# A change to a kernel

A Trainium2 kernel in raw Bass. Each change is traced through the code before it is run; then its result is given, and at the end why.

## The inputs

From the reference program:

~~~python
D_MODEL = 1024
BATCH = 1
SEQ = 128
DEPTH = 1
DEC_BATCH = 1
DEC_SEQ = 512
PAST_LEN = 128
GRID_W = 64
H_A = 8
D_HA = 64
W_A = H_A * D_HA
WIN_H = 8
WIN_W = 16
QB_W = 16
BAND_W = 2 * WIN_W
H_B = 4
D_K = 128
D_V = 128
W_B = H_B * D_V
CONV_K = 5
CHUNK = 64
ROPE_BASE = 10000.0
N_GROUPS = 4
EXP_PER_GROUP = 8
N_EXPERTS = N_GROUPS * EXP_PER_GROUP
TOP_K = 2
D_FF_E = 256
EPS = 1e-6
IN_WIDTH = 3 * W_A + 2 * H_B * D_K + 2 * W_B + 4 * H_B + 2 * D_MODEL
kernel_name = "hybrid_na_gdn_hmoe_diffusion_step"
~~~

The reference program's inputs, by name, type and shape:

~~~text
x_prompt: float32 [1, 128, 1024]
x_sample: float32 [1, 512, 1024]
c: float32 [1, 1024]
cache_attn_k: float32 [1, 1, 128, 8, 64]
cache_attn_v: float32 [1, 1, 128, 8, 64]
state_delta_fwd: float32 [1, 1, 4, 128, 128]
state_delta_bwd: float32 [1, 1, 4, 128, 128]
c_ctx: float32 [1024]
norm1_w: float32 [1, 1024]
norm2_w: float32 [1, 1024]
w_mod: float32 [1, 1024, 6144]
b_mod: float32 [1, 6144]
w_in: float32 [1, 1024, 5648]
conv_w: float32 [1, 5, 1536]
a_log: float32 [1, 2, 4]
dt_bias: float32 [1, 2, 4]
q_norm_w: float32 [1, 64]
k_norm_w: float32 [1, 64]
rpb: float32 [1, 8, 15, 31]
o_norm_w: float32 [1, 128]
w_proj_a: float32 [1, 512, 1024]
w_proj_b: float32 [1, 512, 1024]
w_out: float32 [1, 1024, 1024]
w_router_g: float32 [1, 1024, 4]
b_router_g: float32 [1, 4]
w_router_e: float32 [1, 1024, 32]
b_router_e: float32 [1, 32]
w_exp_gate: float32 [1, 32, 1024, 256]
w_exp_up: float32 [1, 32, 1024, 256]
w_exp_down: float32 [1, 32, 256, 1024]
~~~

## The kernel

This version passes the check below. Parts that the changes do not touch are left out, as marked.

~~~python
from contextlib import ExitStack
import numpy as np
import concourse.bass as bass
from concourse import mybir
F32 = mybir.dt.float32
I32 = mybir.dt.int32
BF16 = mybir.dt.bfloat16
ALU = mybir.AluOpType
ACT = mybir.ActivationFunctionType
AX_X = mybir.AxisListType.X
P = 128
D = 1024
KC = D // P
SEQ, DEC_SEQ, PAST = 128, 512, 128
TOK = SEQ + DEC_SEQ
T = TOK // P
GRID_W, ROWS = 64, DEC_SEQ // 64
H_A, D_HA, W_A = 8, 64, 512
# ... lines 19 to 24 left out
H_B, DK, W_B = 4, 128, 512
CONV_K = 5
LEVELS = [1, 2, 4, 8, 16, 32, 64]
# ... lines 28 to 34 left out
HALF = 512
# ... lines 36 to 41 left out
BLOCK = {name: n for n, name in enumerate(BLOCKS)}
RING = 3
# ... lines 44 to 50 stand in the diff
def constants():
    i = np.arange(P)
    up = (i[:, None] <= i[None, :]).astype(np.float32)
    low = up.T.copy()
    slow = (i[:, None] < i[None, :]).astype(np.float32)
# ... lines 56 to 63 stand in the diff
            b = i // n
            m = (b[None, :] % 2 == 1) & (b[:, None] == b[None, :] - 1)
            lv.append((m if d == 0 else m.T).astype(np.float32))
    return c, np.concatenate(lv, axis=1)
def build(nc, t):
    with ExitStack() as ctx:
        arena = ctx.enter_context(nc.sbuf_tensor("arena", [P, 53000], F32))
        banks = [ctx.enter_context(nc.psum_tensor(f"bank{n}", [P, HALF], F32)) for n in range(8)]
# ... lines 72 to 75 left out
        top = [0]
        def cut(*shape):
            n = int(np.prod(shape))
            v = arena[:, top[0]:top[0] + n]
            top[0] += n
            assert top[0] <= 53000, top[0]
            if len(shape) == 2:
                v = v.rearrange("p (a b) -> p a b", a=shape[0])
            if len(shape) == 3:
                v = v.rearrange("p (a b c) -> p a b c", a=shape[0], b=shape[1])
            if len(shape) == 4:
                v = v.rearrange("p (a b c d) -> p a b c d", a=shape[0], b=shape[1], c=shape[2])
            return v
        const = cut(C_F32)
        ident, upper, lower = (const[:, o:o + P] for o in (C_IDENT, C_UP, C_LOW))
# ... lines 91 to 96 stand in the diff
        mod_row = cut(2, HALF)
        stat = cut(2, T)
# ... lines 99 to 103 left out
        oa_at = top[0]
        oaT = cut(H_A // 2, TOK)
        shared = top[0]
        shift_bc = cut(2, D)
        scale_bc = cut(2, D)
        low_end = top[0]
# ... lines 110 to 114 left out
        top[0] = low_end
# ... lines 116 to 118 left out
        top[0] = norm_end
# ... lines 120 to 133 left out
        top[0] = low_end
        o_acc = cut(T, W_B)
        phase_c = top[0]
        level_mask = cut(2 * len(LEVELS) * P // 2).bitcast(BF16).rearrange("p (d n c) -> p d n c", d=2, n=len(LEVELS))
        rope = cut(4, 2, 64)
# ... lines 139 to 141 left out
        gt = cut(12, 2 * T * H_B)
        qkstat = cut(T, 16)
        qkv = cut(T, 3 * W_B)
        kdT = cut(H_B, TOK)
        qdT = cut(H_B, TOK)
        phase_b = top[0]
        xc = cut(2, XC)
        yc = cut(2, YC)
        ys = cut(2, YC)
        sq_b = cut(2, 2 * W_B)
# ... lines 152 to 168 stand in the diff
        osq = cut(2, W_B)
        ostat = cut(T, 8)
        zs = cut(2, W_B)
# ... lines 172 to 198 left out
        end = top[0]
        top[0] = phase_c + 2 * 2 * D + 2 * W_B + T * 8 + 2 * W_B
        h2_tok = cut(2, D)
        top[0] = phase_c + 2 * 2 * D + 4 * W_B + T * 8 + H_B * TOK + 4 * HALF
        bmod_c = cut(8, HALF)
        norm_c = cut(D)
        top[0] = end
# ... lines 206 to 209 left out
        rows_in = [shift_bc[:, 0], shift_bc[:, 1], scale_bc[:, 0], scale_bc[:, 1]]
        rowsT = [flat(hT)[:, n * D:(n + 1) * D].rearrange("p (k n) -> p k n", k=KC) for n in range(2)]
# ... lines 212 to 225 stand in the diff
                  "eup_mm", "silu_done", "hid_ready", "hidT_mm", "hidT_ready", "down_mm", "acc_done", "y_ready",
# ... lines 227 to 234 stand in the diff
        for s in range(2):
            sem(f"v_scratch{s}")
# ... lines 237 to 248 left out
        S = sems
# ... lines 250 to 255 left out
        def read_by(name):
# ... lines 257 to 261 left out
            if name in ("qa", "ka", "va"):
                return S["proj_mm"], T * (("qa", "ka", "va").index(name) + 1)
            if name in ("qb", "kb", "vb"):
                return S["cm_mm"], 4 * (("qb", "kb", "vb").index(name) + 1)
            if name == "zb":
                return S["z_mm"], T
# ... lines 268 to 273 stand in the diff
                ins.then_inc(S[signal], 1)
                eng.wait_ge(S[signal], counts[signal])
            return step
        def barrier(eng, n):
            eng.drain().then_inc(S["phase"], 1)
            eng.wait_ge(S["phase"], 4 * n)
        tok0 = [i * P for i in range(T)]
        block = ctx.enter_context(nc.Block())
        @block.sync
        def _(sp):
            sp.dma_start(cT, t["cT"]).then_inc(S["c_in"], 16)
# ... lines 285 to 322 left out
        def _(pool):
# ... lines 324 to 326 left out
            pool.dma_start(const, t["const"]).then_inc(S["consts_in"], 16)
            pool.dma_start(rows, t["rows"]).then_inc(S["consts_in"], 16)
            pool.dma_start(bmod_a[0:2], t["bmod"][:, 0:4]).then_inc(S["consts_in"], 16)
            pool.dma_start(norm_a[0:2], t["norm_w"][:, 0]).then_inc(S["consts_in"], 16)
            for i in range(T):
                pool.dma_start(x_sb[:, i, :], t["x"][i]).then_inc(S[f"x_in{i}"], 16)
            pool.dma_start(kctx, t["kctx"]).then_inc(S["kv_ctx_in"], 16)
            pool.dma_start(vctx, t["vctx"]).then_inc(S["kv_ctx_in"], 16)
# ... lines 335 to 347 left out
            for m in range(N_CB):
# ... lines 349 to 354 left out
                if m == 3:
                    pool.dma_start(bias[:, 0], t["bias"][2].rearrange("p (h k) -> p h k", h=H_A)).then_inc(S["bias_in0"], 16)
            pool.wait_ge(S["k_out"], 32)
            barrier(pool, 1)
            pool.dma_start(level_mask, t["level_mask"].rearrange("p (d n c) -> p d n c", d=2, n=len(LEVELS))).then_inc(S["b_in"], 16)
            pool.dma_start(rope, t["rope"].rearrange("p (a b c) -> p a b c", a=4, b=2)).then_inc(S["b_in"], 16)
            pool.dma_start(conv_w, t["conv_w"].rearrange("p (a b) -> p a b", a=12)).then_inc(S["b_in"], 16)
            pool.dma_start(w_ab, t["w_ab"].rearrange("p (a b) -> p a b", a=KC)).then_inc(S["b_in"], 16)
# ... lines 363 to 400 stand in the diff
            pool.dma_start(w_router, t["w_router"].rearrange("p (a b) -> p a b", a=KC)).then_inc(S["b_in"], 16)
            for i in range(T):
# ... lines 403 to 405 left out
            pool.dma_start(payload, t["payload"].rearrange("p (r t n) -> p r t n", r=2, t=T)).then_inc(S["b_in"], 16)
            barrier(pool, 3)
            pool.wait_ge(S["table"], 16)
            pool.wait_ge(S["b_in"], 128)
# ... lines 410 to 439 left out
        def _(act):
# ... lines 441 to 443 left out
            act.wait_ge(S["c_in"], 16)
# ... lines 445 to 450 left out
            def norm_act(n, x):
# ... lines 452 to 458 left out
                act.wait_ge(S["pads"], 1)
# ... lines 460 to 475 left out
            for u in range(2 * T):
# ... lines 477 to 481 left out
                step(sc.activation(headstat[:, u % 2, 8:16], headstat[:, u % 2, 0:8], ACT.Sqrt, bias=eps_col,
                                   scale=1.0 / D_HA), "headstd")
# ... lines 484 to 533 left out
            for c in range(12):
# ... lines 535 to 537 left out
                else:
                    act.wait_ge(S["pads"], 2)
                step(sc.activation(xc[:, c % 2, 2:2 + SEQ], banks[2 * (c % 2) + 1][:, 0:SEQ], ACT.Copy))
                step(sc.activation(xc[:, c % 2, 4 + SEQ:4 + TOK], banks[2 * (c % 2)][:, :], ACT.Copy), "xc_ready")
# ... lines 542 to 544 left out
            for i in range(T):
# ... lines 546 to 549 left out
                step(sc.activation(sq_b[:, i % 2, :], qkv[:, i, 0:2 * W_B], ACT.Square), "sq_ready")
            act.wait_ge(S["qksum"], T)
            step(sc.activation(qkstat[:, :, 8:16], qkstat[:, :, 0:8], ACT.Sqrt, bias=eps_col), "qkstd")
            for i in range(T):
                for g in range(2):
# ... lines 555 to 583 stand in the diff
                    act.wait_ge(S["osum"], i - 1)
                step(sc.activation(osq[:, i % 2, :], o_acc[:, i, :], ACT.Square), "osq_ready")
            act.wait_ge(S["osum"], T)
            step(sc.activation(ostat[:, :, 4:8], ostat[:, :, 0:4], ACT.Sqrt, bias=eps_col, scale=1.0 / DK), "ostd")
            def ob_out(i):
                act.wait_ge(S["obT_mm"], i + 1)
                step(sc.activation(obT[:, :, tok0[i]:tok0[i] + P],
                                   banks[4 + i % 2][:, :].rearrange("p (a b) -> p a b", a=4), ACT.Copy), "obT_ready")
# ... lines 592 to 666 left out
        def _(dve):
# ... lines 668 to 671 left out
            dve.wait_ge(S["consts_in"], 64)
# ... lines 673 to 751 left out
            dve.wait_ge(S["b_in"], 64)
# ... lines 753 to 756 left out
            for d in range(2):
                g0 = gt[:, 0, d * T * H_B:(d + 1) * T * H_B].rearrange("p (t h) -> p t h", t=T)
                step(v.tensor_tensor(g0, a_by_dir[:, d], rows[:, R_DT + 4 * d:R_DT + 4 * d + 4].unsqueeze(1).to_broadcast([P, T, H_B]), ALU.add))
                step(v.tensor_copy(gt[:, 2, d * T * H_B:(d + 1) * T * H_B].rearrange("p (t h) -> p t h", t=T), b_by_dir[:, d]))
            step(v.scalar_tensor_tensor(gt[:, 1, :], gt[:, 0, :], -1.0, gt[:, 0, :], ALU.mult, ALU.max), "g_raw")
            dve.wait_ge(S["g_act"], 1)
            step(v.scalar_tensor_tensor(gt[:, 6, :], gt[:, 0, :], 0.0, gt[:, 6, :], ALU.max, ALU.add))
            for d in range(2):
                gd = gt[:, 0, d * T * H_B:(d + 1) * T * H_B].rearrange("p (t h) -> p t h", t=T)
                sd = gt[:, 6, d * T * H_B:(d + 1) * T * H_B].rearrange("p (t h) -> p t h", t=T)
# ... lines 767 to 772 stand in the diff
            step(v.tensor_tensor(gt[:, 11, :], gt[:, 9, :], gt[:, 10, :], ALU.subtract), "gc_used")
            def tok_out(c):
                dve.wait_ge(S["tok_mm"], c + 1)
                b = 4 + 2 * (c % 2)
                step(v.tensor_copy(qkv[:, 0, c * P:(c + 1) * P], banks[b + 1][:, 0:P]))
                step(v.tensor_copy(qkv[:, 1:T, c * P:(c + 1) * P], banks[b][:, :].rearrange("p (a b) -> p a b", a=4)), "tok_ready")
            for c in range(12):
# ... lines 780 to 784 left out
                for j in range(1, CONV_K):
                    step(v.scalar_tensor_tensor(y, xc[:, c % 2, j:j + YC], conv_w[:, c, j:j + 1], y, ALU.mult, ALU.add),
# ... lines 787 to 796 left out
            for i in range(T):
                qk = qkv[:, i, 0:2 * W_B].rearrange("p (h c) -> p h c", h=8)
                step(v.tensor_tensor(qk, qk, qkstat[:, i, 0:8].unsqueeze(2).to_broadcast([P, 8, DK]), ALU.mult),
                     "rope_done" if i == 0 else "dve_step")
                if i >= 1:
                    pairs = qkv[:, i, 0:2 * W_B].rearrange("p (h c two) -> p h c two", h=8, two=2)
                    x1, x2_ = pairs[:, :, :, 0], pairs[:, :, :, 1]
                    cos = rope[:, i - 1, 0, :].unsqueeze(1).to_broadcast([P, 8, 64])
                    sin = rope[:, i - 1, 1, :].unsqueeze(1).to_broadcast([P, 8, 64])
# ... lines 806 to 809 left out
                    step(v.tensor_tensor(x1, ropet[:, 0], ropet[:, 1], ALU.subtract))
# ... lines 811 to 868 stand in the diff
                step(v.tensor_reduce(ostat[:, i, 0:4], osq[:, i % 2, :].rearrange("p (h c) -> p h c", h=4), AX_X, ALU.add), "osum")
            dve.wait_ge(S["ostd"], 1)
            step(v.reciprocal(ostat[:, :, 0:4], ostat[:, :, 4:8]))
            onw = rows[:, R_ON:R_ON + DK].unsqueeze(1).to_broadcast([P, H_B, DK])
            for i in range(T):
                o = o_acc[:, i, :].rearrange("p (h c) -> p h c", h=4)
                step(v.tensor_tensor(o, o,
                                     ostat[:, i, 0:4].unsqueeze(2).to_broadcast([P, H_B, DK]), ALU.mult))
                step(v.tensor_tensor(o, o, onw, ALU.mult))
                dve.wait_ge(S["zs_ready"], i + 1)
                step(v.tensor_tensor(o_acc[:, i, :], o_acc[:, i, :], zs[:, i % 2, :], ALU.mult), "ob_ready")
            dve.wait_ge(S["b_in"], 112)
# ... lines 881 to 1004 left out
        def _(pe):
            mm = nc.tensor.matmul
# ... lines 1007 to 1016 left out
            def mod_bc(j):
                pe.wait_ge(S["row_ready"], j + 1)
                pe.wait_ge(S["consts_in"], 64)
# ... lines 1020 to 1045 left out
            pe.wait_ge(S["kv_ctx_in"], 32)
# ... lines 1047 to 1128 left out
            pe.wait_ge(S["b_in"], 64)
# ... lines 1130 to 1145 left out
            for c in range(12):
# ... lines 1147 to 1152 left out
                for k in range(KC):
                    mm(banks[2 * (c % 2) + 1][:, 0:SEQ], w[:, k, :], hT[:, k, 0:SEQ], start=(k == 0), stop=(k == KC - 1))
                for k in range(KC):
                    last = mm(banks[2 * (c % 2)][:, :], w[:, k, :], hT[:, k, SEQ:TOK], start=(k == 0), stop=(k == KC - 1))
                last.then_inc(S["cm_mm"], 1)
# ... lines 1158 to 1163 stand in the diff
                if c >= 1:
                    turn_conv(c - 1)
            turn_conv(11)
            for i in range(T):
                pe.wait_ge(S["rope_done"], i + 1)
                for g in range(2):
                    if i >= 2:
                        pe.wait_ge(S["kqT_ready"], 2 * (i - 2) + g + 1)
                    elif i == 0:
                        pe.wait_ge(S["xc_ready"], 12)
                    for h in range(H_B):
# ... lines 1175 to 1254 stand in the diff
                if i >= 2:
                    pe.wait_ge(S["obT_ready"], i - 1)
                for a in range(4):
                    last = nc.tensor.transpose(banks[4 + i % 2][:, a * P:(a + 1) * P], o_acc[:, i, a * P:(a + 1) * P], ident)
# ... lines 1259 to 1309 left out
            pe.wait_ge(S["b_in"], 112)
# ... lines 1311 to 1407 left out
def layout(i):
# ... lines 1409 to 1428 left out
    row = np.concatenate([f["q_norm_w"][0], f["k_norm_w"][0], f["o_norm_w"][0], f["b_router_g"][0], f["b_router_e"][0],
# ... lines 1430 to 1454 left out
    inv = 10000.0 ** (-np.arange(DK // 4, dtype=np.float32) / (DK // 4))
# ... lines 1456 to 1458 left out
def kernel(**inputs):
# ... lines 1460 to 1478 left out
    state = r["out_new_state"].transpose(0, 2, 1, 3).reshape(2, 1, 1, H_B, DK, DK)
    return (y[:SEQ].reshape(1, SEQ, D), y[SEQ:].reshape(1, DEC_SEQ, D), r["out_new_k"].reshape(1, 1, SEQ, H_A, D_HA),
            r["out_new_v"].reshape(1, 1, SEQ, H_A, D_HA), state[0], state[1])
~~~

## The check

Each version is built for the chip and then run in the instruction-level simulator with its race detector on. The run must end, and the outputs must be finite and agree with the reference within bounds. A version can fail by a data race, a semaphore race, a deadlock, NaN or inf, wrong values, a read of memory that it has not written, or a refusal by the build. The simulator fills memory that was never written with NaN and refuses most reads of bytes that still belong to an earlier tile.

## Change 1, to the kernel above

~~~diff
--- before.py
+++ after.py
@@ -44,7 +44,8 @@
 C_IDENT, C_UP, C_LOW, C_ONES, C_SLOW = (n * P for n in range(5))
 C_NEG = 5 * P
 C_SEL = 7 * P
-C_F32 = 9 * P
+C_SWAP = 9 * P
+C_F32 = 10 * P
 R_QN, R_KN, R_ON, R_BR, R_DT, R_AL, R_FIRST = 0, 64, 128, 256, 292, 300, 308
 R_IOTA = R_FIRST + EXP_PER_GROUP
 R_ALL = R_IOTA + N_EXPERTS
@@ -56,8 +57,9 @@
     neg = [(1 - up) * -BIG, (1 - low) * -BIG]
     sel = np.zeros((P, 2, P), np.float32)
     sel[0, 0], sel[1, 1] = 1, 1
+    swap = np.eye(P, dtype=np.float32)[i ^ 1]
     c = np.concatenate([np.eye(P, dtype=np.float32), up, low, np.ones((P, P), np.float32), slow, *neg,
-                        sel.reshape(P, -1)], axis=1).astype(np.float32)
+                        sel.reshape(P, -1), swap], axis=1).astype(np.float32)
     lv = []
     for d in range(2):
         for n in LEVELS:
@@ -91,6 +93,7 @@
         ones, earlier = const[:, C_ONES:C_ONES + P], const[:, C_SLOW:C_SLOW + P]
         negmask = [const[:, C_NEG + d * P:C_NEG + (d + 1) * P] for d in range(2)]
         pick = [const[0:2, C_SEL + c * P:C_SEL + (c + 1) * P] for c in range(2)]
+        swap = const[:, C_SWAP:C_SWAP + P]
         rows = cut(R_ALL)
         cT = cut(KC * 2)
         silu_cT = cut(KC, 2)
@@ -152,17 +155,22 @@
         ropet = cut(4, 2 * H_B, 64)
         top[0] = phase_b
         unit = [{}, {}]
-        for k in ("decayT", "gramT", "intraT", "mask0", "mask1", "xs", "inv", "invT"):
-            unit[0][k] = cut(H_B, P)
-            unit[1][k] = cut(H_B, P)
+        q_used = [qkv[:, i, 0:W_B].rearrange("p (h c) -> p h c", h=H_B) for i in range(T)]
+        for d in range(2):
+            for k in ("gramT", "xs", "inv", "state"):
+                unit[d][k] = cut(H_B, P)
+            for k in ("mask", "invT"):
+                unit[d][k] = [cut(H_B, P) for _ in range(2)]
+            unit[d]["vend"], unit[d]["decayT"] = q_used[d], q_used[2 + d]
+        unit[0]["vnew"] = q_used[4]
+        unit[1]["vnew"] = rope.rearrange("p a b c -> p (a b c)").rearrange("p (h c) -> p h c", h=H_B)
         top[0], back = shared, top[0]
-        for k in ("erow", "kexp", "kend", "state"):
-            unit[0][k] = cut(H_B, P)
-            unit[1][k] = cut(H_B, P)
+        for d in range(2):
+            for k in ("intraT", "erow"):
+                unit[d][k] = [cut(H_B, P) for _ in range(2)]
+            unit[d]["cstate"] = mod_row[:, d, :].rearrange("p (h c) -> p h c", h=H_B)
+        assert top[0] <= low_end
         top[0] = back
-        for U in unit:
-            U["nwT"] = U["mask0"]
-            U["vnew"] = U["xs"]
         top[0] = phase_c
         gate1_bc = cut(2, D)
         gate2_bc = cut(2, D)
@@ -212,14 +220,14 @@
         rows_out = [flat(hT)[:, (2 + n) * D:(3 + n) * D] for n in range(3)]
         slots = flat(merged)[:, 4 * D:4 * D + 2 * N_EXPERTS].bitcast(I32).rearrange("p (e n) -> p e n", n=2)
         acc = arena[:, oa_at:oa_at + T * D].rearrange("p (t n) -> p t n", t=T)
-        for n in ("consts_in", "kv_ctx_in", "b_in", "states_in", "c_in", "bias_in0", "bias_in1", "vband_in0", "vband_in1",
+        for n in ("consts_in", "kv_ctx_in", "b_in", "c_in", "bias_in0", "bias_in1", "vband_in0", "vband_in1",
                   "silu_c", "mod_mm", "row_ready", "bc_mm", "bc_done", "ssq_ready", "h_ready",
                   "hT_mm", "hT_ready", "proj_mm", "squared", "headsum", "headstd", "qk_ready", "qkT_mm",
                   "qkT_ready", "va_ready", "kctxT_mm", "kctxT_ready", "k_out",
                   "score_mm", "max_ready", "exp_done", "prob_ready", "probT_mm", "probT_ready", "pv_mm", "pv_used",
                   "ab_mm", "g_raw", "g_act", "g_ready", "gc_mm", "gc_used", "gexp_done",
                   "cm_mm", "xc_ready", "conv_ready", "ys_ready", "tok_mm", "tok_ready", "sq_ready", "qksum", "qkstd",
-                  "rope_done", "kqT_mm", "kqT_ready", "phase", "pads",
+                  "rope_done", "kqT_mm", "kqT_ready", "beta_mm", "beta2_ready", "cstates_out", "phase", "pads",
                   "osq_ready", "osum", "ostd", "z_mm", "zs_ready", "ob_ready", "obT_mm", "obT_ready",
                   "merge_mm", "sig_ready", "merged_ready", "mT_mm", "y_out", "mT_ready", "out_mm", "x2_ready",
                   "logit_mm", "router_exp_in", "router_exp",
@@ -227,8 +235,8 @@
                   "dve_step", "act_step", "pool_step"):
             sem(n)
         for d in range(2):
-            for n in ("row_mm", "kq_mm", "x_mm", "p_mm", "wt_mm", "vn_mm", "o_mm", "erow", "dexp", "xs", "nwt", "dpre",
-                      "bt", "mn", "vn", "os", "prep", "msk", "st"):
+            for n in ("prep_mm", "turn_mm", "x_mm", "q_mm", "step_mm", "erow", "qexp", "dexp", "prep", "coef", "msk",
+                      "xs", "inv", "sub", "step", "state_in"):
                 sem(f"{n}{d}")
         for s in range(RING):
             sem(f"w_in{s}")
@@ -268,6 +276,19 @@
             if kind in ("proj", "ga", "gb"):
                 return S["merge_mm"], T * (int(n) + 1)
             return S["out_mm"], T * (int(n) + 1)
+        NL = len(LEVELS) - 1
+        def tile_of(p, d):
+            return 0 if p == 0 else (p if d == 0 else T - p)
+        def prep_at(p, k):
+            return 3 * p + ("row", "kk", "kq").index(k) + 1
+        def dprep_at(p, k):
+            return 4 * p + ("dpre", "gram", "first", "intra").index(k) + 1
+        def step_at(p, k):
+            return 4 * p + ("ks", "vn", "o", "st").index(k)
+        def bank4(n):
+            return banks[n][:, :].rearrange("p (h c) -> p h c", h=H_B)
+        def per_head(v):
+            return v.unsqueeze(2).to_broadcast([P, H_B, P])
         def stepper(eng, own, counts):
             def step(ins, signal=own):
                 counts[signal] = counts.get(signal, 0) + 1
@@ -363,38 +384,46 @@
             pool.wait_ge(S["gexp_done"], 1)
             pool.wait_ge(S["kqT_ready"], 2 * T)
             pool.wait_ge(S["b_in"], 64)
+            pool.wait_ge(S["beta2_ready"], 1)
+            for d in range(2):
+                pool.dma_start(unit[d]["state"], t["state0"][d].rearrange("p (h c) -> p h c", h=H_B)).then_inc(S[f"state_in{d}"], 16)
+            def coefs(p):
+                for d in range(2):
+                    U = unit[d]
+                    col = (d * T + tile_of(p, d)) * H_B
+                    if p >= 2:
+                        pool.wait_ge(S[f"step_mm{d}"], step_at(p - 2, "st"))
+                        pool.wait_ge(S[f"step_mm{d}"], step_at(p - 2, "vn"))
+                    step(pool.tensor_tensor(U["invT"][p % 2], ident.unsqueeze(1).to_broadcast([P, H_B, P]),
+                                            per_head(gt[:, 3, col:col + H_B]), ALU.mult))
+                    step(pool.tensor_tensor(U["vend"], level_mask[:, d, 0, :].unsqueeze(1).to_broadcast([P, H_B, P]),
+                                            per_head(gt[:, 8, col:col + H_B]), ALU.mult), f"coef{d}")
+            def q_scaled(p):
+                for d in range(2):
+                    U, i = unit[d], tile_of(p, d)
+                    pool.wait_ge(S[f"erow{d}"], p)
+                    step(pool.tensor_tensor(U["erow"][p % 2], U["erow"][p % 2], qdT[:, :, tok0[i]:tok0[i] + P], ALU.mult), f"qexp{d}")
+            def masks(p, n):
+                for d in range(2):
+                    U = unit[d]
+                    pool.wait_ge(S[f"prep{d}"], dprep_at(p, "gram"))
+                    if NL * p + n > 2:
+                        pool.wait_ge(S[f"x_mm{d}"], NL * p + n - 2)
+                    step(pool.tensor_tensor(U["mask"][n % 2], U["gramT"],
+                                            level_mask[:, d, n, :].unsqueeze(1).to_broadcast([P, H_B, P]), ALU.mult), f"msk{d}")
+            coefs(0)
             for p in range(T):
-                for d in range(2):
-                    U = unit[d]
-                    i = 0 if p == 0 else (p if d == 0 else T - p)
-                    if p == 1:
-                        if d == 0:
-                            pool.wait_ge(S["states_in"], 32)
-                        pool.dma_start(U["state"], t["state0"][d].rearrange("p (h c) -> p h c", h=H_B)).then_inc(S["states_in"], 16)
-                    if p >= 1:
-                        pool.wait_ge(S[f"o_mm{d}"], 2 * p)
-                    col = (d * T + i) * H_B
-                    step(pool.tensor_tensor(U["inv"], ident.unsqueeze(1).to_broadcast([P, H_B, P]),
-                                            gt[:, 3, col:col + H_B].unsqueeze(2).to_broadcast([P, H_B, P]), ALU.mult))
-                    step(pool.tensor_copy(U["invT"], U["inv"]), f"prep{d}")
-                    k_i = qkv[:, i, W_B:2 * W_B].rearrange("p (h c) -> p h c", h=H_B)
-                    step(pool.tensor_tensor(U["kexp"], k_i, gt[:, 4, col:col + H_B].unsqueeze(2).to_broadcast([P, H_B, P]), ALU.mult))
-                    step(pool.tensor_tensor(U["kend"], k_i, gt[:, 5, col:col + H_B].unsqueeze(2).to_broadcast([P, H_B, P]), ALU.mult))
-                    pool.wait_ge(S[f"erow{d}"], p + 1)
-                    step(pool.tensor_tensor(U["erow"], U["erow"], qdT[:, :, tok0[i]:tok0[i] + P], ALU.mult), f"prep{d}")
-                for n in range(len(LEVELS)):
+                for n in range(1, NL + 1):
+                    masks(p, n)
+                    if n == 4 and p + 1 < T:
+                        q_scaled(p + 1)
+                if p + 1 < T:
+                    coefs(p + 1)
+                if p == 1:
                     for d in range(2):
-                        U = unit[d]
-                        if n == 0:
-                            pool.wait_ge(S[f"bt{d}"], 2 * p + 1)
-                        if n >= 2:
-                            pool.wait_ge(S[f"x_mm{d}"], len(LEVELS) * p + n - 1)
-                        step(pool.tensor_tensor(U[f"mask{n % 2}"], U["gramT"],
-                                                level_mask[:, d, n, :].unsqueeze(1).to_broadcast([P, H_B, P]), ALU.mult), f"msk{d}")
-                if p == 0:
-                    for d in range(2):
-                        pool.wait_ge(S[f"os{d}"], 2)
-                        pool.dma_start(t["new_state"][d], unit[d]["state"]).then_inc(S["states_in"], 16)
+                        pool.wait_ge(S[f"step{d}"], step_at(0, "st"))
+                        pool.dma_start(t["new_state"][d], unit[d]["cstate"]).then_inc(S["cstates_out"], 16)
+            pool.wait_ge(S["cstates_out"], 32)
             barrier(pool, 2)
             pool.dma_start(bmod_c[0:2], t["bmod"][:, 4:12]).then_inc(S["b_in"], 16)
             pool.dma_start(norm_c[0:2], t["norm_w"][:, 1]).then_inc(S["b_in"], 16)
@@ -555,29 +584,33 @@
                     act.wait_ge(S["kqT_mm"], 2 * i + g + 1)
                     step(sc.activation((qdT, kdT)[g][:, :, tok0[i]:tok0[i] + P],
                                        banks[2 * (i % 2) + g][:, :].rearrange("p (a b) -> p a b", a=4), ACT.Copy), "kqT_ready")
+            def decay_exp(p):
+                for d in range(2):
+                    U = unit[d]
+                    act.wait_ge(S[f"prep_mm{d}"], prep_at(p, "row"))
+                    if p >= 1:
+                        if p >= 3:
+                            act.wait_ge(S[f"step_mm{d}"], step_at(p - 2, "o"))
+                        step(sc.activation(U["erow"][p % 2], bank4(6 + d), ACT.Exp), f"erow{d}")
+                    act.wait_ge(S[f"prep{d}"], dprep_at(p, "dpre"))
+                    step(sc.activation(U["decayT"], U["decayT"], ACT.Exp), f"dexp{d}")
+            def inv_out(p, n):
+                for d in range(2):
+                    act.wait_ge(S[f"turn_mm{d}"], NL * p + n + 1)
+                    step(sc.activation(unit[d]["inv"], bank4(2 * d), ACT.Copy), f"inv{d}")
+            decay_exp(0)
             for p in range(T):
-                for d in range(2):
-                    U = unit[d]
-                    B0 = banks[4 * d][:, :].rearrange("p (h c) -> p h c", h=H_B)
-                    act.wait_ge(S[f"row_mm{d}"], p + 1)
-                    if p >= 1:
-                        act.wait_ge(S[f"o_mm{d}"], 2 * p)
-                    step(sc.activation(U["erow"], B0, ACT.Exp), f"erow{d}")
-                    act.wait_ge(S[f"dpre{d}"], p + 1)
-                    step(sc.activation(U["decayT"], U["decayT"], ACT.Exp), f"dexp{d}")
-                for n in range(len(LEVELS)):
+                inv_out(p, 0)
+                for n in range(1, NL + 1):
                     for d in range(2):
-                        U = unit[d]
-                        B0 = banks[4 * d][:, :].rearrange("p (h c) -> p h c", h=H_B)
-                        act.wait_ge(S[f"x_mm{d}"], len(LEVELS) * p + n + 1)
-                        if n >= 1:
-                            act.wait_ge(S[f"p_mm{d}"], len(LEVELS) * p + n)
-                        step(sc.activation(U["xs"], B0, ACT.Copy), f"xs{d}")
-                for d in range(2):
-                    U = unit[d]
-                    B0 = banks[4 * d][:, :].rearrange("p (h c) -> p h c", h=H_B)
-                    act.wait_ge(S[f"wt_mm{d}"], p + 1)
-                    step(sc.activation(U["nwT"], B0, ACT.Copy, scale=-1.0), f"nwt{d}")
+                        act.wait_ge(S[f"x_mm{d}"], NL * p + n)
+                        if NL * p + n > 1:
+                            act.wait_ge(S[f"q_mm{d}"], NL * p + n - 1)
+                        step(sc.activation(unit[d]["xs"], bank4(2 * d), ACT.Copy), f"xs{d}")
+                    if n < NL:
+                        inv_out(p, n)
+                    if n == 3 and p + 1 < T:
+                        decay_exp(p + 1)
             barrier(act, 2)
             for i in range(T):
                 if i >= 2:
@@ -767,6 +800,8 @@
                 step(v.scalar_tensor_tensor(gd, sd, -1.0, gt[:, 8, 4 * d:4 * d + 4].unsqueeze(1).to_broadcast([P, T, H_B]), ALU.mult, ALU.mult))
             step(v.tensor_scalar(gt[:, 7, :], gt[:, 7, :], 1.0, None, ALU.add))
             step(v.reciprocal(gt[:, 3, :], gt[:, 7, :]), "g_ready")
+            dve.wait_ge(S["beta_mm"], 1)
+            step(v.scalar_tensor_tensor(gt[:, 8, :], gt[:, 3, :], -1.0, banks[7][:, 80:80 + 2 * T * H_B], ALU.mult, ALU.mult), "beta2_ready")
             dve.wait_ge(S["gc_mm"], 1)
             n = 2 * T * H_B
             step(v.tensor_copy(gt[:, 9:11, :], banks[7][:, 128:128 + 2 * n].rearrange("p (a b) -> p a b", a=2)))
@@ -811,58 +846,100 @@
                     step(v.tensor_tensor(x2_, ropet[:, 2], ropet[:, 3], ALU.add), "rope_done")
             dve.wait_ge(S["kqT_ready"], 2 * T)
             dve.wait_ge(S["gexp_done"], 1)
-            for d in range(2):
-                step(v.memset(unit[d]["state"], 0.0), f"st{d}")
+            def decay_pre(p):
+                for d in range(2):
+                    U = unit[d]
+                    col = (d * T + tile_of(p, d)) * H_B
+                    dve.wait_ge(S[f"prep_mm{d}"], prep_at(p, "row"))
+                    for h in range(H_B):
+                        step(v.scalar_tensor_tensor(U["decayT"][:, h], bank4(6 + d)[:, h], gt[:, 10, col + h:col + h + 1], negmask[d],
+                                                    ALU.subtract, ALU.add), f"prep{d}" if h == H_B - 1 else "dve_step")
+            def gram_out(p):
+                for d in range(2):
+                    U = unit[d]
+                    dve.wait_ge(S[f"prep_mm{d}"], prep_at(p, "kk"))
+                    dve.wait_ge(S[f"dexp{d}"], p + 1)
+                    if p >= 1:
+                        dve.wait_ge(S[f"msk{d}"], NL * p)
+                    step(v.tensor_tensor(U["gramT"], bank4(6 + d), U["decayT"], ALU.mult), f"prep{d}")
+                for d in range(2):
+                    U = unit[d]
+                    dve.wait_ge(S[f"coef{d}"], p + 1)
+                    step(v.tensor_tensor(U["vend"], U["gramT"], U["vend"], ALU.mult))
+                    step(v.tensor_tensor(U["invT"][p % 2], U["invT"][p % 2], U["vend"], ALU.add), f"prep{d}")
+            def intra_out(p):
+                for d in range(2):
+                    U = unit[d]
+                    dve.wait_ge(S[f"prep_mm{d}"], prep_at(p, "kq"))
+                    if p >= 2:
+                        dve.wait_ge(S[f"step_mm{d}"], step_at(p - 2, "o"))
+                    step(v.tensor_tensor(U["intraT"][p % 2], bank4(6 + d), U["decayT"], ALU.mult), f"prep{d}")
+            def residual(p):
+                for d in range(2):
+                    U, i = unit[d], tile_of(p, d)
+                    col = (d * T + i) * H_B
+                    dve.wait_ge(S[f"step_mm{d}"], step_at(p, "ks"))
+                    step(v.tensor_tensor(U["vnew"], bank4(4 + d), per_head(gt[:, 4, col:col + H_B]), ALU.mult))
+                    step(v.tensor_tensor(U["vnew"], qkv[:, i, 2 * W_B:].rearrange("p (h c) -> p h c", h=H_B), U["vnew"],
+                                         ALU.subtract), f"step{d}")
+            def values_out(p):
+                for d in range(2):
+                    U = unit[d]
+                    col = (d * T + tile_of(p, d)) * H_B
+                    dve.wait_ge(S[f"step_mm{d}"], step_at(p, "vn"))
+                    if p + 1 < T:
+                        step(v.tensor_tensor(U["vend"], bank4(4 + d), per_head(gt[:, 5, col:col + H_B]), ALU.mult))
+                    step(v.tensor_copy(U["vnew"], bank4(4 + d)), f"step{d}")
+            def outputs(p):
+                for d in range(2):
+                    i = tile_of(p, d)
+                    first = d == 0 if p == 0 else p <= 2
+                    dve.wait_ge(S[f"step_mm{d}"], step_at(p, "o"))
+                    if first:
+                        step(v.tensor_copy(o_acc[:, i, :], banks[4 + d][:, :]), f"step{d}")
+                    else:
+                        step(v.tensor_tensor(o_acc[:, i, :], o_acc[:, i, :], banks[4 + d][:, :], ALU.add), f"step{d}")
+            def states(p):
+                for d in range(2):
+                    U = unit[d]
+                    col = (d * T + tile_of(p, d)) * H_B
+                    dve.wait_ge(S[f"step_mm{d}"], step_at(p, "st"))
+                    if p == 0:
+                        step(v.tensor_copy(U["cstate"], bank4(4 + d)), f"step{d}")
+                    else:
+                        if p == 1:
+                            dve.wait_ge(S[f"state_in{d}"], 16)
+                        for h in range(H_B):
+                            step(v.scalar_tensor_tensor(U["state"][:, h], U["state"][:, h], gt[:, 9, col + h:col + h + 1],
+                                                        bank4(4 + d)[:, h], ALU.mult, ALU.add),
+                                 f"step{d}" if h == H_B - 1 else "dve_step")
+            decay_pre(0)
+            gram_out(0)
+            intra_out(0)
             for p in range(T):
-                for d in range(2):
-                    U = unit[d]
-                    i = 0 if p == 0 else (p if d == 0 else T - p)
-                    col = (d * T + i) * H_B
-                    A = banks[4 * d][:, :].rearrange("p (h c) -> p h c", h=H_B)
-                    B = banks[4 * d + 1][:, :].rearrange("p (h c) -> p h c", h=H_B)
-                    C = banks[4 * d + 2][:, :].rearrange("p (h c) -> p h c", h=H_B)
-                    dve.wait_ge(S[f"row_mm{d}"], p + 1)
-                    dve.wait_ge(S[f"erow{d}"], p + 1)
-                    for h in range(H_B):
-                        step(v.scalar_tensor_tensor(U["decayT"][:, h], A[:, h], gt[:, 10, col + h:col + h + 1], negmask[d],
-                                                    ALU.subtract, ALU.add), f"dpre{d}" if h == H_B - 1 else "dve_step")
-                    dve.wait_ge(S[f"dexp{d}"], p + 1)
-                    dve.wait_ge(S[f"kq_mm{d}"], p + 1)
-                    if p >= 1:
-                        dve.wait_ge(S[f"o_mm{d}"], 2 * p)
-                    step(v.tensor_tensor(U["gramT"], B, U["decayT"], ALU.mult), f"bt{d}")
-                    step(v.tensor_tensor(U["intraT"], C, U["decayT"], ALU.mult), f"bt{d}")
-                for n in range(len(LEVELS)):
+                for n in range(1, NL + 1):
                     for d in range(2):
                         U = unit[d]
-                        B = banks[4 * d + 1][:, :].rearrange("p (h c) -> p h c", h=H_B)
-                        C = banks[4 * d + 2][:, :].rearrange("p (h c) -> p h c", h=H_B)
-                        dve.wait_ge(S[f"p_mm{d}"], len(LEVELS) * p + n + 1)
-                        step(v.tensor_tensor(U["inv"], U["inv"], B, ALU.subtract))
-                        step(v.tensor_tensor(U["invT"], U["invT"], C, ALU.subtract), f"mn{d}")
-                for d in range(2):
-                    U = unit[d]
-                    B = banks[4 * d + 1][:, :].rearrange("p (h c) -> p h c", h=H_B)
-                    dve.wait_ge(S[f"vn_mm{d}"], p + 1)
-                    step(v.tensor_copy(U["vnew"], B), f"vn{d}")
-                for d in range(2):
-                    U = unit[d]
-                    i = 0 if p == 0 else (p if d == 0 else T - p)
-                    col = (d * T + i) * H_B
-                    C = banks[4 * d + 2][:, :].rearrange("p (h c) -> p h c", h=H_B)
-                    O = banks[4 * d + 3][:, :]
-                    first = d == 0 if p == 0 else p <= 2
-                    dve.wait_ge(S[f"o_mm{d}"], 2 * p + 1)
-                    if first:
-                        step(v.tensor_copy(o_acc[:, i, :], O), f"os{d}")
-                    else:
-                        step(v.tensor_tensor(o_acc[:, i, :], o_acc[:, i, :], O, ALU.add), f"os{d}")
-                    dve.wait_ge(S[f"o_mm{d}"], 2 * p + 2)
-                    for h in range(H_B):
-                        step(v.scalar_tensor_tensor(U["state"][:, h], U["state"][:, h], gt[:, 9, col + h:col + h + 1], C[:, h],
-                                                    ALU.mult, ALU.add), f"os{d}" if h == H_B - 1 else "dve_step")
-                if p == 0:
-                    dve.wait_ge(S["states_in"], 64)
+                        dve.wait_ge(S[f"q_mm{d}"], NL * p + n)
+                        step(v.tensor_tensor(U["invT"][p % 2], U["invT"][p % 2], bank4(2 * d + 1), ALU.subtract), f"sub{d}")
+                    if n == 1 and p >= 2:
+                        residual(p - 1)
+                    if n == 2 and p >= 1:
+                        values_out(p - 1)
+                    if n == 3:
+                        if p >= 1:
+                            outputs(p - 1)
+                        if p + 1 < T:
+                            decay_pre(p + 1)
+                    if n == 4 and p >= 1:
+                        states(p - 1)
+                    if n == 5 and p + 1 < T:
+                        gram_out(p + 1)
+                    if n == 6 and p + 1 < T:
+                        intra_out(p + 1)
+            residual(T - 1)
+            values_out(T - 1)
+            outputs(T - 1)
             barrier(dve, 2)
             for i in range(T):
                 dve.wait_ge(S["osq_ready"], i + 1)
@@ -1158,6 +1235,7 @@
                 if c == 0:
                     pe.wait_ge(S["g_ready"], 1)
                     n = T * H_B
+                    mm(banks[7][:, 80:80 + 2 * n], swap, gt[:, 3, 0:2 * n], start=True, stop=True).then_inc(S["beta_mm"], 1)
                     mm(banks[7][:, 128:128 + 2 * n], ones, gt[:, 0, 0:2 * n], start=True, stop=True)
                     mm(banks[7][:, 128 + 2 * n:128 + 3 * n], upper, gt[:, 0, 0:n], start=True, stop=True)
                     mm(banks[7][:, 128 + 3 * n:128 + 4 * n], lower, gt[:, 0, n:2 * n], start=True, stop=True).then_inc(S["gc_mm"], 1)
@@ -1175,80 +1253,132 @@
                         o = g * W_B + h * DK
                         last = nc.tensor.transpose(banks[2 * (i % 2) + g][:, h * P:(h + 1) * P], qkv[:, i, o:o + P], ident)
                     last.then_inc(S["kqT_mm"], 1)
-            NL = len(LEVELS)
             pe.wait_ge(S["kqT_ready"], 2 * T)
             pe.wait_ge(S["tok_ready"], 12)
-            for p in range(T):
-                tile = [0 if p == 0 else (p if d == 0 else T - p) for d in range(2)]
-                for d in range(2):
-                    U, i = unit[d], tile[d]
-                    b = 4 * d
+            def row_sums(p):
+                for d in range(2):
+                    i = tile_of(p, d)
                     if p >= 1:
-                        pe.wait_ge(S[f"nwt{d}"], p)
-                        pe.wait_ge(S[f"os{d}"], 2 * p)
+                        pe.wait_ge(S[f"prep{d}"], dprep_at(p - 1, "intra"))
                     for h in range(H_B):
                         col = (d * T + i) * H_B + h
-                        last = mm(banks[b][:, h * P:(h + 1) * P], gt[:, 0, col:col + 1].to_broadcast([P, P]), (upper, lower)[d], start=True, stop=True)
-                    last.then_inc(S[f"row_mm{d}"], 1)
+                        last = mm(banks[6 + d][:, h * P:(h + 1) * P], gt[:, 0, col:col + 1].to_broadcast([P, P]), (upper, lower)[d], start=True, stop=True)
+                    last.then_inc(S[f"prep_mm{d}"], 1)
+            def key_key(p):
+                for d in range(2):
+                    i = tile_of(p, d)
+                    pe.wait_ge(S[f"prep{d}"], dprep_at(p, "dpre"))
+                    if p >= 1:
+                        pe.wait_ge(S[f"erow{d}"], p)
+                    kd = kdT[:, :, tok0[i]:tok0[i] + P]
+                    for h in range(H_B):
+                        last = mm(banks[6 + d][:, h * P:(h + 1) * P], kd[:, h], kd[:, h], start=True, stop=True)
+                    last.then_inc(S[f"prep_mm{d}"], 1)
+            def key_query(p):
+                for d in range(2):
+                    i = tile_of(p, d)
+                    pe.wait_ge(S[f"prep{d}"], dprep_at(p, "gram"))
                     kd, qd = kdT[:, :, tok0[i]:tok0[i] + P], qdT[:, :, tok0[i]:tok0[i] + P]
                     for h in range(H_B):
-                        mm(banks[b + 1][:, h * P:(h + 1) * P], kd[:, h], kd[:, h], start=True, stop=True)
-                        last = mm(banks[b + 2][:, h * P:(h + 1) * P], kd[:, h], qd[:, h], start=True, stop=True)
-                    last.then_inc(S[f"kq_mm{d}"], 1)
-                for n in range(NL):
-                    for d in range(2):
-                        U = unit[d]
-                        b = 4 * d
-                        if n == 0:
-                            pe.wait_ge(S[f"dpre{d}"], p + 1)
-                            pe.wait_ge(S[f"prep{d}"], 2 * p + 1)
-                            pe.wait_ge(S[f"bt{d}"], 2 * p + 2)
-                        else:
-                            pe.wait_ge(S[f"mn{d}"], NL * p + n)
-                        pe.wait_ge(S[f"msk{d}"], NL * p + n + 1)
-                        for h in range(H_B):
-                            last = mm(banks[b][:, h * P:(h + 1) * P], U[f"mask{n % 2}"][:, h], U["inv"][:, h], start=True, stop=True)
-                        last.then_inc(S[f"x_mm{d}"], 1)
-                    for d in range(2):
-                        U = unit[d]
-                        b = 4 * d
-                        pe.wait_ge(S[f"xs{d}"], NL * p + n + 1)
-                        for h in range(H_B):
-                            mm(banks[b + 1][:, h * P:(h + 1) * P], U["invT"][:, h], U["xs"][:, h], start=True, stop=True)
-                            last = mm(banks[b + 2][:, h * P:(h + 1) * P], U["xs"][:, h], U["invT"][:, h], start=True, stop=True)
-                        last.then_inc(S[f"p_mm{d}"], 1)
+                        last = mm(banks[6 + d][:, h * P:(h + 1) * P], kd[:, h], qd[:, h], start=True, stop=True)
+                    last.then_inc(S[f"prep_mm{d}"], 1)
+            def turn_inv(p, n):
+                for d in range(2):
+                    if n == 0:
+                        pe.wait_ge(S[f"prep{d}"], dprep_at(p, "first"))
+                        if p >= 1:
+                            pe.wait_ge(S[f"xs{d}"], NL * p)
+                    else:
+                        pe.wait_ge(S[f"sub{d}"], NL * p + n)
+                    for h in range(H_B):
+                        last = nc.tensor.transpose(banks[2 * d][:, h * P:(h + 1) * P], unit[d]["invT"][p % 2][:, h], ident)
+                    last.then_inc(S[f"turn_mm{d}"], 1)
+            def couple(p, n):
                 for d in range(2):
                     U = unit[d]
-                    pe.wait_ge(S[f"mn{d}"], NL * (p + 1))
-                    pe.wait_ge(S[f"prep{d}"], 2 * p + 2)
+                    pe.wait_ge(S[f"inv{d}"], NL * p + n)
+                    pe.wait_ge(S[f"msk{d}"], NL * p + n)
                     for h in range(H_B):
-                        last = mm(banks[4 * d][:, h * P:(h + 1) * P], U["kexp"][:, h], U["invT"][:, h], start=True, stop=True)
-                    last.then_inc(S[f"wt_mm{d}"], 1)
-                for d in range(2):
-                    U, i = unit[d], tile[d]
-                    pe.wait_ge(S[f"nwt{d}"], p + 1)
+                        last = mm(banks[2 * d][:, h * P:(h + 1) * P], U["mask"][n % 2][:, h], U["inv"][:, h], start=True, stop=True)
+                    last.then_inc(S[f"x_mm{d}"], 1)
+            def correct(p, n):
+                for d in range(2):
+                    U = unit[d]
+                    pe.wait_ge(S[f"xs{d}"], NL * p + n)
+                    if NL * p + n > 1:
+                        pe.wait_ge(S[f"sub{d}"], NL * p + n - 1)
+                    for h in range(H_B):
+                        last = mm(banks[2 * d + 1][:, h * P:(h + 1) * P], U["xs"][:, h], U["invT"][p % 2][:, h], start=True, stop=True)
+                    last.then_inc(S[f"q_mm{d}"], 1)
+            def key_state(p):
+                for d in range(2):
+                    U, i = unit[d], tile_of(p, d)
                     if p == 1:
-                        pe.wait_ge(S["states_in"], 64)
-                    if p == 0:
-                        pe.wait_ge(S[f"st{d}"], 1)
-                    else:
-                        pe.wait_ge(S[f"os{d}"], 2 * p)
+                        pe.wait_ge(S[f"state_in{d}"], 16)
+                    pe.wait_ge(S[f"step{d}"], step_at(p - 1, "st"))
+                    kd = kdT[:, :, tok0[i]:tok0[i] + P]
                     for h in range(H_B):
-                        out = banks[4 * d + 1][:, h * P:(h + 1) * P]
-                        mm(out, U["invT"][:, h], qkv[:, i, 2 * W_B + h * P:2 * W_B + (h + 1) * P], start=True, stop=False)
-                        last = mm(out, U["nwT"][:, h], U["state"][:, h], start=False, stop=True)
-                    last.then_inc(S[f"vn_mm{d}"], 1)
+                        last = mm(banks[4 + d][:, h * P:(h + 1) * P], kd[:, h], U["state"][:, h], start=True, stop=True)
+                    last.then_inc(S[f"step_mm{d}"], 1)
+            def new_values(p):
+                for d in range(2):
+                    U, i = unit[d], tile_of(p, d)
+                    pe.wait_ge(S[f"sub{d}"], NL * (p + 1))
+                    if p >= 1:
+                        pe.wait_ge(S[f"step{d}"], step_at(p, "ks"))
+                    for h in range(H_B):
+                        r = U["vnew"][:, h] if p else qkv[:, i, 2 * W_B + h * P:2 * W_B + (h + 1) * P]
+                        last = mm(banks[4 + d][:, h * P:(h + 1) * P], U["invT"][p % 2][:, h], r, start=True, stop=True)
+                    last.then_inc(S[f"step_mm{d}"], 1)
+            def read_out(p):
                 for d in range(2):
                     U = unit[d]
-                    pe.wait_ge(S[f"vn{d}"], p + 1)
+                    pe.wait_ge(S[f"step{d}"], step_at(p, "vn"))
+                    pe.wait_ge(S[f"prep{d}"], dprep_at(p, "intra"))
+                    if p >= 1:
+                        pe.wait_ge(S[f"qexp{d}"], p)
                     for h in range(H_B):
-                        out = banks[4 * d + 3][:, h * P:(h + 1) * P]
-                        mm(out, U["erow"][:, h], U["state"][:, h], start=True, stop=False)
-                        last = mm(out, U["intraT"][:, h], U["vnew"][:, h], start=False, stop=True)
-                    last.then_inc(S[f"o_mm{d}"], 1)
+                        out = banks[4 + d][:, h * P:(h + 1) * P]
+                        if p:
+                            mm(out, U["erow"][p % 2][:, h], U["state"][:, h], start=True, stop=False)
+                        last = mm(out, U["intraT"][p % 2][:, h], U["vnew"][:, h], start=(p == 0), stop=True)
+                    last.then_inc(S[f"step_mm{d}"], 1)
+            def next_state(p):
+                for d in range(2):
+                    U, i = unit[d], tile_of(p, d)
+                    pe.wait_ge(S[f"step{d}"], step_at(p, "o"))
                     for h in range(H_B):
-                        last = mm(banks[4 * d + 2][:, h * P:(h + 1) * P], U["kend"][:, h], U["vnew"][:, h], start=True, stop=True)
-                    last.then_inc(S[f"o_mm{d}"], 1)
+                        k = qkv[:, i, W_B + h * P:W_B + (h + 1) * P]
+                        last = mm(banks[4 + d][:, h * P:(h + 1) * P], k, U["vend"][:, h], start=True, stop=True)
+                    last.then_inc(S[f"step_mm{d}"], 1)
+            row_sums(0)
+            key_key(0)
+            key_query(0)
+            turn_inv(0, 0)
+            for p in range(T):
+                for n in range(1, NL + 1):
+                    couple(p, n)
+                    if n == 3 and p >= 1:
+                        read_out(p - 1)
+                    correct(p, n)
+                    if n == 1 and p >= 2:
+                        key_state(p - 1)
+                    if n == 2 and p >= 1:
+                        new_values(p - 1)
+                    if n == 3 and p + 1 < T:
+                        row_sums(p + 1)
+                    if n == 4 and p >= 1:
+                        next_state(p - 1)
+                    if n == 5 and p + 1 < T:
+                        key_key(p + 1)
+                    if n < NL:
+                        turn_inv(p, n)
+                    elif p + 1 < T:
+                        turn_inv(p + 1, 0)
+                        key_query(p + 1)
+            key_state(T - 1)
+            new_values(T - 1)
+            read_out(T - 1)
             barrier(pe, 2)
             def turn_ob(i):
                 pe.wait_ge(S["ob_ready"], i + 1)
~~~

### Trace

1. The hunks, in order.
- Constants: `C_SWAP = 9*P`, `C_F32 = 10*P`, a `swap` matrix and its view (+128 words).
- Units: `invT`, `intraT`, `erow` are doubled, as `mask` already was. `vend`, `decayT`, `vnew` alias the q columns of `qkv` and `rope`; `cstate` aliases `mod_row`.
- Semaphores: `states_in` goes; `beta_mm`, `beta2_ready`, `cstates_out` come; a new per-direction set.
- Helpers: `NL = 6`, `tile_of`, `prep_at`, `dprep_at`, `step_at`, `bank4`.
- Pool: `state0` loads, `coefs`, `q_scaled`, `masks`, `cstate` stores.
- ACT: `decay_exp` reads banks 6+d; `inv_out` and `xs` read banks 2d.
- DVE: `gt[:, 8]` from `banks[7][:, 80:120]`.
- DVE: the pipelined recurrence on banks 6+d, 4+d, 2d+1.
- PE: the `swap` matmul into `banks[7][:, 80:120]`.
- PE: the pipelined recurrence.

2. Space. After `phase_b`: per direction 4 + 2×2 = 8 cuts of 512 words, 8192 in all, as before (8×2×512). After `shared`: 2×2×2×512 = 4096 words, and `low_end - shared` = 2×2×1024 = 4096, so the assert holds with equality. The arena total with the 128 added words depends on lines left out.

3. Aliases. The q columns are last read by the `kqT_mm` transposes; Pool and DVE both wait `kqT_ready >= 10` before writing `vend` and `decayT`. `rope` is last read by DVE itself, in `step` calls that wait for completion, before `values_out(0)` writes `vnew`. The `state0` DMAs over the conv scratch also follow `kqT_ready >= 10`. `cstate` is written by `states(0)`, stored after `step{d} >= 3`, and `cstates_out >= 32` precedes barrier 2. Every alias has its wait.

4. The new matmul on bank 7. With n = T×H_B = 20, PE issues at c == 0, after `g_ready >= 1`:
- `mm(banks[7][:, 80:80 + 2 * n], swap, ...).then_inc(S["beta_mm"], 1)`, columns 80:120;
- three more matmuls into columns 128:168, 168:188, 188:208, the last with `gc_mm`.

DVE runs `dve.wait_ge(S["beta_mm"], 1)`, then reads `banks[7][:, 80:120]` on all 128 partitions, and only afterwards reaches `dve.wait_ge(S["gc_mm"], 1)`. Is that read kept apart from the three following PE writes? PE has no wait between the `swap` matmul and the `ones` matmul, so nothing puts them after `beta2_ready`. DVE's wait on `gc_mm` stands one line too late to put the read after them. The Trainium skill, "PSUM — Partial Sum Buffer", states that two engines on one bank and quadrant collide even at disjoint columns, and that guarding goes by bank, not by address. This is an unordered PE write and DVE read on bank 7, present on every schedule.

5. Data in those columns. `start=True` at column 128 clears the bank's written-bits but leaves the data, so columns 80:120 survive. `turn_conv` writes `banks[7][:, 0:128]` later; its waits are left out. `gt[:, 8]` is overwritten after the DVE loop that reads `gt[:, 8, 4*d:4*d+4]`, each step awaited. The DVE instruction has one PSUM input, which is legal.

6. Removed waits around the row sums. The old DVE code had `dve.wait_ge(S[f"erow{d}"], p + 1)` before reading bank A. New `decay_pre(p)` waits only `prep_mm{d} >= prep_at(p, "row")`. For p = 0 ACT skips the `erow` activation, so DVE reads alone. For p = 1 both engines wait `prep_mm{d} >= 4`; ACT then reads `bank4(6 + d)` for `erow` and DVE reads `bank4(6 + d)[:, h]`. ACT's wait on `dpre` comes after its read. The same page counts ScalarE read against VectorE read as a collision. A second unordered pair, on banks 6 and 7, for p = 1 to 4.

7. Counts of `prep_mm` and `prep`. PE issues row, kk, kq per p: 1,2,3, then 4,5,6, up to 15. DVE signals dpre, gram, first, intra: 1 to 4, then 5 to 8. `key_key(1)` overwrites bank 6+d after `prep >= 5` and `erow >= 1`; `key_query(1)` after `prep >= 6`; `row_sums(2)` after `prep >= 8`. The PE writes to these banks are each closed. `row_sums(0)` follows `tok_ready >= 12`.

8. Counts of `step_mm` and `step`. p = 0 has no "ks", so vn, o, st = 1, 2, 3, matching `step_at(0, ·)`. p = 1 gives 4 to 7; p = 4 gives 16, 17, 18 with no "st". Bank 4+d: `key_state(1)` waits `step >= 3`, `new_values(1)` 4, `read_out(1)` 5, `next_state(1)` 6. Each write follows the preceding DVE read. `state_in{d}` carries one DMA and is awaited at 16.

9. Banks 2d and 2d+1. `turn_inv(p, n)` waits `sub >= 6p+n`, which follows `q_mm` and so `xs` of that level; `turn_inv(p, 0)` waits `xs >= 6p`. `couple` waits `inv >= 6p+n`: `inv_out(0, 0)` gives 1 for `couple(0, 1)`, and 6 per p. `correct` waits `sub >= 6p+n-1`. At p = 4, n = 6 all counters reach 30, the last value awaited.

10. `vend`, shared by three writers. `coefs(1)` has no own wait; does it overwrite what `gram_out(0)` reads? Pool first passes `x_mm >= 1` in `masks(0, 3)`, which follows `inv >= 1`, `turn_mm >= 1` and `prep >= 3`, the "first" signal. `coefs(2)` waits `step_mm >= 3`, the end of `next_state(0)`, also covering `invT[0]`. `values_out(p)` follows `gram_out(p+1)` on DVE. The chain holds.

11. Cycles. At n = 5 DVE `gram_out(p+1)` needs `msk >= 6p+6`, `coef >= p+2` and kk. Pool's `masks(p, 6)` needs `x_mm >= 6p+4`; `coefs(p+1)` needs `next_state(p-1)`, issued at n = 4. ACT `decay_exp(p+1)` at n = 3 needs `row_sums` and `decay_pre`, both at n = 3 with earlier inputs only. `intra_out` needs `key_query`, behind "first". No wait points forward.

12. Values. Old level 0 gave `invT` = B − B·M·B, with M nonzero only at column r^1; `gt[:, 8]` = −β_r·β_(r^1) times mask times `gramT` is the same term. `invT.T @ (v − gt4·K·S)` equals the old two-matmul sum, and `k.T @ (gt5·vnew)` equals `kend.T @ vnew`. For p = 0 the zero state drops out.

13. Weighing. Space, counts, cycles and arithmetic close on the printed lines. Two PSUM bank conflicts stay open. The first met is step 4: DVE's read of `banks[7][:, 80:120]` after `beta_mm`, against the three PE matmuls into columns 128:208, at c == 0. Step 6, ACT and DVE on banks 6+d from p = 1, comes later and is of the same kind. The forecast is a data race reported on bank 7.

Verdict before the run: it fails with a data race (chance of passing: 14 in 100).

### Result

The version failed with a data race.

~~~text
PsumBankConflict: PSUM bank conflict (core 0): DVE READ(bank7) and the earlier PE WRITE(bank7) both use PSUM bank 7, partitions 0-31, and nothing orders them: the earlier instruction is PE instruction #584 and engine DVE is only synchronized with PE instructions through #581.
Prior Instruction I-8855 :  PE Matmult out=[dt.float32@bank7_set+188:[[512, 128], [1, 20]]] in=[dt.float32@arena_set+31079:[[53000, 128], [1, 20]], dt.float32@arena_set+256:[[53000, 128], [1, 128]]] start_tensor_calc=True stop_tensor_calc=True tile_size=(128, 128) tile_position=(0, 0)  update:S[gc_mm]++1
Current Instruction I-4920 : DVE TensorScalarPtr wait:S[beta_mm]>=1 out=[dt.float32@arena_set+31379:[[53000, 128], [1, 40]]] in=[dt.float32@arena_set+31179:[[53000, 128], [1, 40]], -1, dt.float32@bank7_set+80:[[512, 128], [1, 40]]] op0=AluOpType.mult reverse0=False op1=AluOpType.mult reverse1=False apply_transpose=False is_tensor_scalar_addr=False is_scalar_tensor_tensor=True is_tensor_tensor_scan=False negate_second_output=False  update:S[beta2_ready]++1
~~~

## Trying a fix

Step 4 found this fault. The DVE read of `banks[7][:, 80:120]` is ordered only through PE #581, the `swap` matmul that raises `beta_mm`; PE #584, the `lower` matmul at column 188 with `gc_mm`, stays unordered. The `gc_mm` wait must precede the read. Step 6's pair on banks 6+d needs `erow` awaited too.

~~~diff
--- before.py
+++ after.py
@@ -802,6 +802,6 @@
             step(v.reciprocal(gt[:, 3, :], gt[:, 7, :]), "g_ready")
             dve.wait_ge(S["beta_mm"], 1)
+            dve.wait_ge(S["gc_mm"], 1)
             step(v.scalar_tensor_tensor(gt[:, 8, :], gt[:, 3, :], -1.0, banks[7][:, 80:80 + 2 * T * H_B], ALU.mult, ALU.mult), "beta2_ready")
-            dve.wait_ge(S["gc_mm"], 1)
             n = 2 * T * H_B
             step(v.tensor_copy(gt[:, 9:11, :], banks[7][:, 128:128 + 2 * n].rearrange("p (a b) -> p a b", a=2)))
@@ -852,4 +852,6 @@
                     col = (d * T + tile_of(p, d)) * H_B
                     dve.wait_ge(S[f"prep_mm{d}"], prep_at(p, "row"))
+                    if p >= 1:
+                        dve.wait_ge(S[f"erow{d}"], p)
                     for h in range(H_B):
                         step(v.scalar_tensor_tensor(U["decayT"][:, h], bank4(6 + d)[:, h], gt[:, 10, col + h:col + h + 1], negmask[d],
~~~

The `gc_mm` increment follows all four bank-7 matmuls, none of which waits on `beta2_ready`, so the earlier wait closes the pair without a cycle. `erow{d}` rises once per p from 1, so its count is p; ACT raises it before awaiting that direction's dpre, also without a cycle. `turn_conv` likely awaits `gc_used`, which still follows both DVE reads. The remaining risk is a left-out line, the arena total or an alias; passing is more likely than not. Chance of passing: 82 in 100.

The patched version passed the check.

The run confirms that the patched version passes in the simulator; it was not run on a chip. The moved `gc_mm` wait cures the reported fault and makes the kept `beta_mm` wait redundant. The `erow` wait puts DVE's read of bank 6+d after ACT's. No run tested that hunk alone, so no message shows the fault that it removes. What `turn_conv` awaits was a guess at left-out lines.

## Why change 1 failed

The deciding rule comes from the Trainium skill, "PSUM — Partial Sum Buffer": two engines may not use one bank and quadrant at once, even at disjoint columns. Before the change the three matmuls were safe because DVE read the bank only before `g_ready`, for which PE waits, or after `gc_mm`. A chip would be harmed where the accesses overlap: status 1004 and wrong read data.

The trace in hindsight. Step 4 decided it: it found the `gc_mm` wait one line too late. Step 6 named a second unordered pair; the run stopped before it, and the patched version adds the missing `erow` wait, whose absence was not run alone. Steps 2 (arena total) and 5 (the waits of `turn_conv`) rested on left-out lines and said so; the build accepted the space. The patched version leaves the lines of steps 3, 8 to 10 and 12 unchanged, and those of step 11 except for the `erow` wait added in `decay_pre`, so its pass supports those steps in the simulator only.

To carry over. When a matmul is added into a PSUM bank that other matmuls also write, check that each of those writes is ordered before or after the read wherever both use the same quadrant, even at other columns. When a pipeline is rewritten, check that ACT and DVE reads of one bank and quadrant are still ordered, by the old wait or by another.
